# A change to a kernel

A Trainium2 kernel in raw Bass. Each change is traced through the code before it is run; then its result is given, and at the end why.

## The inputs

From the reference program:

~~~python
D_MODEL = 1024
BATCH = 1
SEQ = 256
DEPTH = 2
GRID_W = 64
CTX_LEN = 256
N_MIXERS = 2
N_A_LAYERS = (DEPTH + N_MIXERS - 1) // N_MIXERS
N_B_LAYERS = DEPTH // N_MIXERS
DN_ALPHA = (2.0 * DEPTH) ** 0.25
DN_BETA = (8.0 * DEPTH) ** -0.25
LN_EPS = 1e-5
CHUNK = 128
ROWS_PER_CHUNK = CHUNK // GRID_W
A_WIDTH = D_MODEL
A_HEADS = 8
A_GROUP = A_WIDTH // A_HEADS
GLA_HEADS = 4
GLA_DK = D_MODEL // 2 // GLA_HEADS
GLA_DV = D_MODEL // GLA_HEADS
GLA_QK = GLA_HEADS * GLA_DK
GLA_V = GLA_HEADS * GLA_DV
GLA_GATE_RANK = 16
GLA_TAU = 16.0
GLA_CHUNK = 64
GLA_IN = 2 * GLA_QK + 2 * GLA_V + 2 * GLA_GATE_RANK
PEER_HEADS = 8
PEER_NKEYS = 128
PEER_EXPERTS = PEER_NKEYS * PEER_NKEYS
PEER_QDIM = 128
PEER_HALF = PEER_QDIM // 2
PEER_TOPK = 16
PEER_BLOCK = 128
HEAD_DIM = 64
MIX_WIDTH = D_MODEL
SB_WIDTH = MIX_WIDTH // 2
SB_HEADS = SB_WIDTH // HEAD_DIM
SSM_WIDTH = MIX_WIDTH - SB_WIDTH
SSM_GROUP = 16
SSM_GROUPS = SSM_WIDTH // SSM_GROUP
SSM_STATE = 64
DSA_KV_HEADS = 4
def setup_inputs(seed=0):
    out = dict(first_inputs(seed))
    for name, value in second_inputs(seed + 1).items():
        if name != "x":
            out[name + "_2"] = value
    return out
def setup_inputs(seed=0):
    import zlib
    import numpy as np
    out = dict(_drawn_inputs(seed))
    spreads = {}
    factors = {'ctx': 3.944,
     'c_ctx': 4.432,
     'b_mod': 3.514,
     'a_norm_g': 32.374,
     'a_norm_b': 35.355,
     'a_b_s': 31.085,
     'b_w_gate': 3.197,
     'b_gate_bias': 8.0,
     'b_gn_g': 54.287,
     'ssm_log_dt_2': 47.056,
     'ssm_lam_re_2': 64.0,
     'ssm_lam_im_2': 54.936,
     'ssm_b_re_2': 64.0,
     'ssm_b_im_2': 52.264,
     'ssm_c_re_2': 64.0,
     'ssm_c_im_2': 64.0,
     'ssm_b_glu_2': 49.284}
    for name, (base, spread) in spreads.items():
        noise = np.random.default_rng([zlib.crc32(name.encode()), seed]).standard_normal(out[name].shape)
        drawn = base * np.exp(spread * noise) if base else spread * noise
        out[name] = __import__('jax').numpy.asarray(drawn.astype(out[name].dtype))
    for name, factor in factors.items():
        out[name] = (out[name] * factor).astype(out[name].dtype)
    return out
~~~

## The kernel

This version passes the check below. Parts that the changes do not touch are left out, as marked.

~~~python
from contextlib import ExitStack
import concourse.bass as bass
from concourse import mybir
F32 = mybir.dt.float32
I32 = mybir.dt.int32
U32 = mybir.dt.uint32
ALU = mybir.AluOpType
ACT = mybir.ActivationFunctionType
AX = mybir.AxisListType.X
EPS = 1e-5
ALPHA = 4.0 ** 0.25
NEG = -3.0e38
# ... lines 13 to 41 left out
    def of(self, *name):
        return self.views[self.turn(*name)]
# ... lines 44 to 57 left out
def beats(n):
    for _ in range(n):
        yield
# ... lines 61 to 70 left out
def cut(view, a, p=128, cols=None):
    n = 2048 if cols is None else a * cols
    return view[0:p, 0:n].rearrange("p (a b) -> p a b", a=a)
class Chip:
    def __init__(self, nc, A, out, ctx):
# ... lines 76 to 83 left out
        self.X = sb("X", [128, 4, 1024])
# ... lines 85 to 97 left out
        self.PV = Slots([PSt[:, 4:8, :]])
# ... lines 99 to 146 left out
        BIG, H, X, SC = self.BIG, self.H, self.X, self.SC
# ... lines 148 to 154 left out
        self.c_v = X[:, 2:4, :]
# ... lines 156 to 187 left out
        xr, xi = X[:, 2:4, :].rearrange("p b n -> p (b n)"), BIG[:, 15360:17408]
# ... lines 189 to 199 left out
        self.LG = Slots([X[:, 2, 256 * i:256 * i + 256] for i in range(4)])
        self.PT = Slots([X[:, 3, 256 * i:256 * i + 256] for i in range(4)])
# ... lines 202 to 205 left out
    def rings(self):
        return (self.wide, self.narrow, self.XP, self.PO, self.PV, self.W, self.BC, self.GR, self.MR, self.LINE["a"], self.LINE["b"], self.DG,
                self.RL, self.LG, self.PT, self.UP, self.DOWN, self.RM, self.WB)
    def begin(self, final):
        self.PS, self.side = self.wide, self.W
        for t in self.tallies():
            t.n, t.final = 0, final
        for r in self.rings():
            r.names, r.order, r.loads, r.final = [], r.names, [0] * r.n, final
    def u_early(self, b):
        return self.BIG[:, (b - 2) * 1024:(b - 1) * 1024]
    def v_early(self, b):
        return self.BIG[:, 2048 + (b - 2) * 1024:2048 + (b - 1) * 1024]
    def u_late(self, b):
        return self.H[:, b, :]
    def v_late(self, b):
        return self.BIG[:, 13312 + b * 1024:14336 + b * 1024]
    def u_of(self, late, b):
        return self.u_late(b) if late else self.u_early(b)
    def v_of(self, late, b):
        return self.v_late(b) if late else self.v_early(b)
    def slab_of(self, slab, k):
        return cut(self.W.of(slab, k), 4, cols=self.width.get(slab, 512))
    def both(self, k):
        return self.a_out[:, k, :] if k < 4 else self.s_y[:, k - 4, :]
    def mod_row(self, l, j, st):
        return self.modd[l, st, j * 1024:(j + 1) * 1024]
    def mod_stored(self, l, j):
        n = (12 * l + 2 * j) // 2 + 1
        return (self.stored[0], 16 * n), (self.stored[1], 16 * n)
    def row(self, *name):
        if self.row_from.get(name) == "dma":
            return self.BC.landed(*name)
        return self.act.at("row", *name, 1)
class Engine:
    def __init__(self, chip, eng, done):
        self.m, self.e, self.done, self.seen = chip, eng, done, {}
    def wait_ge(self, *marks):
        for sem, value in marks:
            if value > self.seen.get(sem, 0):
                self.e.wait_ge(sem, value)
                self.seen[sem] = value
    def barrier(self, *name):
        self.done.note("barrier", *name)
        for t in self.m.tallies():
            if t is not self.done:
                self.wait_ge(t.at("barrier", *name))
    def nothing(self, *args, **kw):
        pass
    begin = silu = mod_load = mod_mm = mod_add = mod_store = fetch = spread = load_bc = modulate = nothing
# ... lines 256 to 262 stand in the diff
    sb_scores = sb_logs = sb_beta = sb_sums = sb_weights = sb_outs = ssm_read = glu = sb_gate = out_part = nothing
    norm_block = up = square = load_w2 = down_begin = down = mlp_out = dsa_begin = dsa_index = nothing
    index_heads = score_mask = score_top = score_bias = dsa_products = dsa_scores = dsa_spread = dsa_outs = end = nothing
    def write(self):
        self.m.PS, self.m.side = self.m.wide, self.m.W
        self.begin()
        self.silu()
        run(self.modulation(0, 0, 4))
        run(self.chunk_mlp([2], False))
        self.peer(0, [2, 3, 0, 1], self.late_mixing(),
                  [(set(), self.modulation(1, 0, 4)), (set(), self.modulation(1, 4, 8)), ({2, 3}, self.gla_ctx())])
        rest = self.gla()
        next(rest)
        self.peer(1, [0, 1], rest, [({0}, self.sb(0, 2))])
        self.tail()
        self.end()
    def late_mixing(self):
        yield from self.modulation(0, 10, 2)
        yield from self.chunk_mlp([3, 0, 1], True)
    def modulation(self, l, first, slabs):
        for n in range(first, first + slabs):
            self.mod_load(l, n)
            self.mod_mm(l, n, 0)
            yield from beats(2)
            self.mod_mm(l, n, 4)
            self.mod_add(l, n)
            self.mod_store(l, n)
            yield
    def rows_work(self, slab, blks, lhs, evac, after=(), pace=0, n=512, kts=8):
        for b in blks:
            def pair(k, w):
                return lhs(k, b), w[:, k % 4, 0:n]
            self.mm((slab, b), pair, slab, 0, kts, 128, n, after)
            yield from beats(pace // 2)
            self.mm((slab, b), pair, slab, 1, kts, 128, n, after, b == blks[-1])
            evac((slab, b), b)
            yield from beats(pace - pace // 2)
    def cols_work(self, slab, cols, rhs, evac, after=(), pace=0, n=256, kts=8):
        for i, (c0, c) in enumerate(cols):
            def pair(k, w):
                return w[:, k % 4, c0:c0 + c], rhs(k)
            self.mm((slab, i), pair, slab, 0, kts, c, n, after)
            yield from beats(pace // 2)
            self.mm((slab, i), pair, slab, 1, kts, c, n, after, i == len(cols) - 1)
            evac((slab, i), i)
            yield from beats(pace - pace // 2)
    def flipped(self, tag, blks):
        return [mark for b in blks for mark in (self.m.act.at("flip", tag, b, 0), self.m.dve.at("flip", tag, b, 1))]
    def HT_of(self, k, b):
        return self.m.HT[:, k, b * 128:(b + 1) * 128]
# ... lines 313 to 316 left out
    def modulated(self, use, l, j_shift, j_scale, blks, spread):
        for st in (1, 0):
# ... lines 319 to 321 left out
            scale, shift = ("mod", use, l, j_scale, st), ("mod", use, l, j_shift, st)
            for name, j in ((scale, j_scale), (shift, j_shift)):
                (self.fetch if spread else self.load_bc)(name, self.m.mod_row(l, j, st), self.m.mod_stored(l, j))
            if spread:
                yield from beats(6)
                self.spread(scale)
                yield
                self.spread(shift)
                yield
            for b in own:
                self.modulate(use, scale, shift, b, b == own[-1])
                if spread:
                    yield
    def layer_norm(self, tag, blks, view, gain, shift):
        for i, b in enumerate(blks):
            self.norm((tag, b), view(b), i % 4, self.m.act.at("gelu", *tag))
            yield
            self.row_op(gain, view(b), ALU.mult, b == blks[-1])
            self.row_op(shift, view(b), ALU.add, b == blks[-1])
            yield
    def chunk_mlp(self, blks, late):
# ... lines 343 to 352 left out
        after = self.flipped((use, "h"), blks)
        gain, shift = ("norm_g", use), ("norm_b", use)
        get(gain, A["a_norm_g"][0], ())
        get(shift, A["a_norm_b"][0], ())
# ... lines 357 to 364 left out
        if late:
            self.spread(gain)
            self.spread(shift)
        yield from together(half(0, u), self.layer_norm(("v", use), blks, v, gain, shift))
# ... lines 369 to 375 left out
        yield from beats(2)
# ... lines 377 to 387 left out
        for st in sts:
            if late:
                self.spread(gates[st])
# ... lines 391 to 401 left out
    def prepare(self, l, b, turn, last):
        m, A = self.m, self.m.A
        get = self.fetch if turn else self.load_bc
        gain, shift = ("ln_g", l, 0, b), ("ln_b", l, 0, b)
        scale, move = ("mod", "peer", l, 4, b), ("mod", "peer", l, 3, b)
        get(gain, A["ln_g"][l, 0], ())
        get(shift, A["ln_b"][l, 0], ())
        get(scale, m.mod_row(l, 4, STREAM[b]), m.mod_stored(l, 4))
        get(move, m.mod_row(l, 3, STREAM[b]), m.mod_stored(l, 3))
        self.norm(("peer", l, b), m.X[:, b, :], 0)
        yield from beats(6)
        for name, op in ((gain, ALU.mult), (shift, ALU.add)):
            if turn:
                self.spread(name)
            yield
            self.row_op(name, m.X[:, b, :], op, True)
            yield
        if turn:
            self.spread(scale)
        yield
        if turn:
            self.spread(move)
        self.modulate(("peer", l), scale, move, b, True)
        yield from beats(2)
        self.flip(("peer", l), b, m.H[:, b, :], m.dve.at("modulated", ("peer", l), b))
        yield
        for n in range(2):
            self.queries_mm(l, b, n, turn, last)
            self.query_rows(l, b, n)
            yield from beats(4)
            self.query_flip(l, b, n)
            yield
        self.prepared.add(b)
    def load_queries(self, l, turn):
        for n in range(2):
            self.load_slab(("wq", l, turn, n), self.m.A["p_w_q"][l], n * 512)
    def route(self, l, u, b, h):
        self.route_scores(l, u, b, h)
        yield
        for r in range(2):
            self.route_top(l, u, r, 0)
            yield
            self.route_top(l, u, r, 1)
            yield
        self.route_pairs(l, u)
        yield
        self.route_pick(l, u, 0)
        yield
        self.route_pick(l, u, 1)
        yield
        self.route_which(l, u)
        yield
        self.route_hot(l, u)
        yield
        self.route_index(l, u)
        yield
        self.route_weights(l, u)
# ... lines 459 to 477 stand in the diff
        yield from late
        self.load_queries(l, 1)
        for b in order[1:]:
            yield from self.prepare(l, b, 1, b == order[-1])
        self.done.note("queries", l)
    def others(self, more):
        for needs, work in more:
            while not needs <= self.settled:
                yield
            yield from work
    def peer(self, l, order, late, more):
        m, A = self.m, self.m.A
        self.prepared, self.settled = set(), set()
        units = [(b, h) for b in order for h in range(8)]
        self.load_queries(l, 0)
        run(self.prepare(l, order[0], 0, True))
        self.keys_load(l)
        run(self.route(l, 0, *units[0]))
        self.barrier("peer", l)
        m.PS = m.narrow
        rest, extra, ends = self.prepare_rest(l, order, late), self.others(more), iter(())
        for u in range(len(units) + 1):
            while u + 1 < len(units) and units[u + 1][0] not in self.prepared:
                next(rest)
# ... lines 502 to 509 stand in the diff
                    self.fetch(names[1], A["ln_g"][l, 1], (), "b")
                    self.fetch(names[2], A["ln_b"][l, 1], (), "b")
                self.activate(l, u - 1)
            if u < len(units) and units[u][1] == 0:
                self.hold(l, units[u][0], order)
            for j in range(16):
                if u < len(units):
                    self.u_gather(l, u, j)
# ... lines 518 to 523 stand in the diff
                if u == 0 and len(order) > 2:
                    next(rest, None)
                for back in (ends, rest):
                    if next(back, 0) != 0:
                        break
                else:
                    next(extra, None)
            for _ in nxt:
                pass
            if u and h == 7:
                for _ in ends:
                    pass
                ends = self.finish(l, b, *names)
                next(ends)
        for work in (ends, extra):
            for _ in work:
                pass
        self.barrier("peer done", l)
        m.PS = m.wide
    def gla_gates(self, blks, bT, raw, pace):
        for b in blks:
            for j in range(2):
                self.gate_rows(b, j, raw(b)[:, j * 512:(j + 1) * 512])
                yield from beats(pace)
                self.gate_sums(b, j, raw(b)[:, j * 512:(j + 1) * 512], bT(j, b), b == blks[-1] and j == 1)
                yield from beats(pace)
    def low_rank(self, use, rhs, dst, after, pace):
        wv = self.m.A["b_w_in"][0]
        slab = ("gate_in", use)
        self.load_slab(slab, wv, 3072, 32)
        yield from self.cols_work(slab, [(0, 32)], rhs, lambda name, i: self.evac(
            name, dst, ACT.Copy, self.m.pool.at("tiles", use)), after, pace)
    def gla_ctx(self):
        m, w = self.m, self.m.A["b_w_in"][0]
        yield from self.modulated("ctx", 1, 0, 1, [2, 3], True)
        yield
        for b in (2, 3):
            self.flip("ctx", b, m.H[:, b, :], m.dve.at("modulated", "ctx", b))
            yield
        after = self.flipped("ctx", (2, 3))
        self.tiles("ctx", [t.at("queries", 0) for t in (m.pe, m.act, m.dve)])
        yield from self.low_rank("ctx", self.HT_ctx, m.glT[0:32, 256:512], after, 2)
        self.load_one("wgate ctx", m.A["wgate"], 33)
        yield from self.gla_gates([2, 3], lambda j, b: m.c_bT[:, 4 * j:4 * j + 4, (b - 2) * 128:(b - 1) * 128],
                                  lambda b: m.X[:, b, :], 3)
        self.done.note("ctx gates")
        heads = [(h * 128, 128) for h in range(4)]
        self.load_slab(("b_in", "ctx", 1), w, 512)
        yield from self.cols_work(("b_in", "ctx", 1), heads, self.HT_ctx, lambda name, h: self.evac(
# ... lines 573 to 578 left out
        for h in range(4):
            for j in range(2):
                self.ctx_decay(h, j)
                yield from beats(2)
                self.ctx_flip(h, j)
                yield from beats(2)
# ... lines 585 to 587 left out
    def gla(self):
# ... lines 589 to 591 left out
        self.tiles("lat", ())
# ... lines 593 to 595 left out
        after = self.flipped("lat", (0, 1))
# ... lines 597 to 602 left out
        def projections():
            for i, dst in enumerate((m.l_q, m.l_k)):
                self.load_slab(("b_in", "lat", i), w, i * 512)
                yield from beats(4 * i)
# ... lines 607 to 646 left out
        for b in range(2):
            gain, gate = ("gn_g", b), ("mod", "lat", 1, 2, b)
# ... lines 649 to 651 left out
            get(gain, m.A["b_gn_g"][0], ())
            get(gate, m.mod_row(1, 2, 0), m.mod_stored(1, 2))
            if b:
                yield from beats(5)
# ... lines 656 to 660 left out
            if b:
                self.spread(gain)
            self.group_gate(b, gain)
            if b:
                yield from beats(2)
            self.flip("Y", b, m.l_Y[:, b, :], m.dve.at("gated Y", b))
            if b:
                self.spread(gate)
            yield from self.mixer_out(("b_out", b), m.A["b_w_out"][0], {0: gate}, [b], self.flipped("Y", [b]), 4 * b)
# ... lines 670 to 695 left out
    def columns(self, slab, rhs, dst, after, pace=1):
        for i in range(4):
            self.column(slab, i, rhs, dst, after)
            yield from beats(pace)
# ... lines 700 to 703 left out
    def sb(self, b, pace):
# ... lines 705 to 709 left out
        self.flip(("sb", b), b, m.X[:, b, :], m.dve.at("settled", 1, b))
        after = self.flipped(("sb", b), [b])
        yield from beats(pace)
# ... lines 713 to 730 left out
        yield from beats(pace)
        yield from self.out_and_norm(("sb_out", b), b, (m.A["ln_mix_g_2"][0], m.A["ln_mix_b_2"][0]), m.both,
                                     [m.act.at("sbo", b, 7), m.dve.at("sb gated", b)])
    def state_space(self, b, pace):
# ... lines 735 to 739 left out
        for n in range(1 - b, 16):
            self.local_scan(b, n)
            yield from beats(pace)
# ... lines 743 to 746 left out
        for n in range(15):
            self.spread_scan(b, n)
            yield from beats(pace)
    def attention(self, b, q, k, v, pace):
# ... lines 751 to 759 left out
        for g in range(2):
# ... lines 761 to 765 left out
            yield from beats(2 * pace)
            self.sb_beta(b, g)
            yield from beats(2 * pace)
# ... lines 769 to 773 left out
            yield from beats(2 * pace)
# ... lines 775 to 778 left out
    def out_and_norm(self, tag, b, rows, lhs, after):
        m = self.m
        w = m.A["sb_ssm_w_out_2" if tag[0] == "sb_out" else "dsa_w_out_2"][0]
        gain, shift = (*tag, "g"), (*tag, "b")
        self.load_bc(gain, rows[0], ())
        self.load_bc(shift, rows[1], ())
# ... lines 785 to 790 left out
        self.norm_block(tag, b, gain, shift)
    def mlp(self, l, b):
        m, tag = self.m, ("mlp", l, b)
        self.flip(tag, 2, m.X[:, b, :])
        after = self.flipped(tag, [2])
# ... lines 796 to 803 left out
        gain, shift = (*tag, "g"), (*tag, "b")
        self.load_bc(gain, m.A["ln_ffn_g_2"][l], ())
        self.load_bc(shift, m.A["ln_ffn_b_2"][l], ())
# ... lines 807 to 812 left out
        self.norm_block(tag, b, gain, shift)
    def dsa(self, b):
        m = self.m
        self.flip(("dsa", b), b, m.X[:, b, :])
# ... lines 817 to 845 left out
    def dsa_project(self, b):
        m, w = self.m, self.m.A["dsa_w"]
        for n, dst in ((2, m.d_k[:, :, b * 128:(b + 1) * 128]), (0, m.d_q[:, 0:4, :]), (1, m.d_q[:, 4:8, :])):
            self.side_slab(("dsa", b, n), w, n * 512)
            yield from beats(2)
            yield from self.columns(("dsa", b, n), self.block_of(b), dst, ())
class Tensor(Engine):
# ... lines 853 to 865 left out
    def spread(self, name, lines="a"):
        m = self.m
        ring = m.LINE[lines]
        r, line = ring.turn(*name), ring.of(*name)
        for n in range(2):
            ps = m.PS.take("row", *name, n)
            self.wait_ge(ring.landed(*name), *m.PS.emptied("row", *name, n))
            self.e.matmul(ps, m.ones[32 * r:32 * r + 1, :], line[:, n * 512:(n + 1) * 512], start=True,
                          stop=True).then_inc(*self.done("row", *name, n))
        ring.free(name, self.done.last())
# ... lines 876 to 884 left out
    def mm(self, name, pair, slab, part, kts, p, n, after, last=False):
# ... lines 886 to 940 left out
    def block_begin(self, l, b):
        m = self.m
        m.PV.take(l, b)
        self.wait_ge(*m.PV.emptied(l, b))
    def v_sum(self, l, u, j, b, h):
        m = self.m
        pv = m.PV.of(l, b)
        self.wait_ge(m.act.at("diagonal", l, u, j + 1), m.GR.landed("v", l, u, j), m.GR.landed("v", l, u, j + 1))
        for n in range(2):
            for i in range(2):
                row, dg = m.GR.of("v", l, u, j + i), m.DG.of(l, u, j + i)
                for r in range(2):
                    p = slice(64 * r, 64 * r + 64)
                    mm = self.e.matmul(pv[64 * i:64 * i + 64, 2 * r + n, :], dg[p, :],
# ... lines 955 to 962 left out
    def gate_rows(self, b, j, gs):
        m, use = self.m, "ctx" if b > 1 else "lat"
        ps = m.PS.take("gate", b, j)
        self.wait_ge(m.act.at("evac", ("gate_in", use), 0), m.W.landed(f"wgate {use}"), m.pool.at("tiles", use),
                     *m.PS.emptied("gate", b, j))
        w = cut(m.W.of(f"wgate {use}"), 2, 33, 512)
        self.e.matmul(ps, m.glT[:, b * 128:(b + 1) * 128], w[:, j, :], start=True, stop=True).then_inc(
            *self.done("gate", b, j))
        if b % 2 and j:
            m.W.free((f"wgate {use}",), self.done.last())
    def gate_sums(self, b, j, gs, bT, last):
        m, use = self.m, "ctx" if b > 1 else "lat"
        ps = m.PS.take("gsum", b, j)
        self.wait_ge(m.dve.at("gate", b, j), *m.PS.emptied("gsum", b, j))
# ... lines 977 to 1196 left out
        self.wait_ge(m.dve.at("softmax", b, h), *m.PS.emptied("p", b, h))
        for sk in range(b + 1):
            mm = self.e.transpose(ps[:, sk * 128:(sk + 1) * 128], lg[:, sk * 128:(sk + 1) * 128], m.ident[:, :])
        mm.then_inc(*self.done("p", b, h))
        m.LG.free((b, h), self.done.last())
    def dsa_outs(self, b, h):
        m, kv = self.m, h // 4
        r = slice(64 * (h % 2), 64 * (h % 2) + 64)
        ps, pt = m.PS.take("o", b, h), m.PT.of(b, h)
        self.wait_ge(m.act.at("p", b, h), *m.PS.emptied("o", b, h))
        for sk in range(b + 1):
            mm = self.e.matmul(ps[r, 0:128], m.d_v[:, sk, kv * 64:(kv + 1) * 64], pt[:, sk * 128:(sk + 1) * 128],
                               start=sk == 0, stop=sk == b)
        mm.then_inc(*self.done("o", b, h))
        m.PT.free((b, h), self.done.last())
class Scalar(Engine):
    def begin(self):
        self.wait_ge(self.m.pool.at("constants"))
    def silu(self):
        m = self.m
        self.wait_ge((m.once["cT"], 16))
        self.e.activation(m.scS[:, :, :], m.scT[:, :, :], ACT.Sigmoid).then_inc(*self.done("silu"))
    def mod_store(self, l, n):
        m, at = self.m, (12 * l + n) % 2
        self.wait_ge(m.dve.at("mod", l, n))
        self.e.dma_start(m.modd[l, :, n * 512:(n + 1) * 512], m.MR.of(l, n)).then_inc(m.stored[at], 16)
        m.MR.free((l, n), (m.stored[at], 16 * ((12 * l + n) // 2 + 1)))
    def spread(self, name, lines="a"):
        m = self.m
        view = m.BC.of(*name)
        self.wait_ge(*m.BC.emptied(*name))
        for n in range(2):
            self.wait_ge(m.pe.at("row", *name, n))
            self.e.activation(view[:, n * 512:(n + 1) * 512], m.PS.of("row", *name, n), ACT.Copy).then_inc(
                *self.done("row", *name, n))
            m.PS.free(("row", *name, n), self.done.last())
    def flip(self, tag, b, src, *after):
        m = self.m
        self.wait_ge(m.pe.at("flip", tag, b, 0))
        self.e.activation(m.HT[:, 0:4, b * 128:(b + 1) * 128],
                          m.PS.of("flip", tag, b, 0).rearrange("p (a b) -> p a b", a=4), ACT.Copy).then_inc(
            *self.done("flip", tag, b, 0))
        m.PS.free(("flip", tag, b, 0), self.done.last())
    def evac(self, name, dst, func, *after, by=0):
        m = self.m
        if by:
            return
        p, n = dst.shape[0], dst.shape[1]
        self.wait_ge(m.pe.at("mm", *name), *after)
# ... lines 1246 to 1251 stand in the diff
    def query_rows(self, l, b, n):
        m = self.m
        self.wait_ge(m.pe.at("q", l, b, n), m.dve.at("modulated", ("peer", l), b))
        self.e.activation(m.SC[:, n * 512:(n + 1) * 512], m.PS.of("q", l, b, n), ACT.Copy).then_inc(
            *self.done("qrow", l, b, n))
        m.PS.free(("q", l, b, n), self.done.last())
    def query_flip(self, l, b, n):
        m = self.m
        self.wait_ge(m.pe.at("qf", l, b, n))
        self.e.activation(m.QT[:, b, 4 * n:4 * n + 4, :], m.PS.of("qf", l, b, n).rearrange("p (h t) -> p h t", h=4),
                          ACT.Copy).then_inc(*self.done("QT", l, b, n))
        m.PS.free(("qf", l, b, n), self.done.last())
    def keys_load(self, l):
        m = self.m
        self.e.dma_start(m.kbd[0:64, 0:128], m.A["keysT"][l, 0]).then_inc(m.once[f"keys{l}a"], 16)
        self.e.dma_start(m.kbd[64:128, 128:256], m.A["keysT"][l, 1]).then_inc(m.once[f"keys{l}b"], 16)
    def route_scores(self, l, u, b, h):
        m = self.m
        self.wait_ge(m.pe.at("route", l, u))
        if u > 1:
            self.wait_ge(m.dve.at("halves", l, u - 2))
        self.e.activation(m.SCU[:, u % 2, :], m.PS.of("route", l, u)[:, 0:256], ACT.Copy).then_inc(
            *self.done("route", l, u))
        m.PS.free(("route", l, u), self.done.last())
    def route_index(self, l, u):
        m = self.m
        w = m.WT[:, u % 4, :]
        self.wait_ge(m.dve.at("logits", l, u))
        self.e.activation(w, w, ACT.Exp, accum_out=m.sums[:, 0:1]).then_inc(*self.done("route exp", l, u))
    def hold(self, l, b, order):
        m = self.m
        xp = m.XP.take(l, b)
        for n in range(2):
            self.wait_ge(m.dve.at("modulated", ("peer", l), b), *m.XP.emptied(l, b))
            self.e.activation(xp[:, n, :], m.H[:, b, n * 512:n * 512 + 512], ACT.Copy).then_inc(*self.done("held", l, b))
    def activate(self, l, u):
        m = self.m
        av = m.ACTV[:, u % 4, :]
        self.wait_ge(m.dve.at("dot", l, u, 15))
        self.e.activation(av, av, ACT.Gelu_apprx_tanh).then_inc(*self.done("gelu", l, u))
    def v_sum(self, l, u, j, b, h):
        m = self.m
        for i in (j, j + 1):
            dg = m.DG.take(l, u, i)
# ... lines 1296 to 1302 stand in the diff
        self.e.activation(m.tmp[0:64, n, :], pv[64:128, n, :], ACT.Copy).then_inc(*self.done())
        self.e.activation(m.tmp[64:128, n, :], pv[0:64, 2 + n, :], ACT.Copy).then_inc(*self.done("fold", l, b, n))
    def gate_rows(self, b, j, gs):
        m = self.m
        self.wait_ge(m.pe.at("gate", b, j), self.done.last())
        if b > 1:
            self.wait_ge(m.dve.at("modulated", "ctx", 3))
        self.e.activation(gs, m.PS.of("gate", b, j), ACT.Abs).then_inc(*self.done())
        self.wait_ge(self.done.last())
        self.e.activation(gs, gs, ACT.Exp, scale=-1.0).then_inc(*self.done())
        self.wait_ge(self.done.last())
        self.e.activation(gs, gs, ACT.Ln, bias=1.0).then_inc(*self.done("softplus", b, j))
    def gate_sums(self, b, j, gs, bT, last):
        m = self.m
        self.wait_ge(m.pe.at("gsum", b, j))
        self.e.activation(bT, m.PS.of("gsum", b, j).rearrange("p (h t) -> p h t", h=4), ACT.Copy,
                          scale=1.0 / 16.0).then_inc(*self.done("gsum", b, j))
        m.PS.free(("gsum", b, j), self.done.last())
    def ctx_decay(self, h, j):
        m = self.m
        self.wait_ge(m.dve.at("ctx decay", h, j))
        self.e.activation(m.c_KD, m.c_KD, ACT.Exp).then_inc(*self.done("ctx decay", h, j))
        b3 = m.c_bT[:, 4 * j + h, :].rearrange("p (c t) -> p c t", t=64)
        self.e.activation(m.ctxdc[:, :], b3[:, :, 0 if j else 63], ACT.Exp).then_inc(*self.done("ctx dc", h, j))
    def ctx_flip(self, h, j):
        m = self.m
        self.wait_ge(m.pe.at("ctx kd", h, j))
        self.e.activation(m.c_KE, m.PS.of("kd", h, j)[:, 0:256].rearrange("p (b t) -> p b t", b=2),
                          ACT.Copy).then_inc(*self.done("ctx ke", h, j))
        m.PS.free(("kd", h, j), self.done.last())
    def lat_decay(self, h, j):
        m, i = self.m, (h % 2) * 2 + j
        bt = m.l_bT[:, 4 * j + h, :]
        b3 = bt.rearrange("p (c t) -> p c t", t=64)
        self.wait_ge(m.dve.at("lat decay", h, j))
        self.e.activation(m.l_KD[:, j, :], m.l_KD[:, j, :], ACT.Exp).then_inc(*self.done("lat decay", h, j))
        self.e.activation(m.l_EB[:, j, :], bt, ACT.Exp).then_inc(*self.done("grow", h, j))
        self.e.activation(m.l_EN[:, j, :], bt, ACT.Exp, scale=-1.0).then_inc(*self.done("shrink", h, j))
        self.e.activation(m.l_dcs[:, i, :], b3[:, :, 0 if j else 63], ACT.Exp).then_inc(*self.done("decays", h, j))
    def lat_flip(self, h, j):
        m, i = self.m, (h % 2) * 2 + j
        self.wait_ge(m.pe.at("lat kd", h, j))
        self.e.activation(m.l_KE[:, i, :, :], m.PS.of("lkd", h, j)[:, 0:256].rearrange("p (b t) -> p b t", b=2),
                          ACT.Copy).then_inc(*self.done("lat ke", h, j))
        m.PS.free(("lkd", h, j), self.done.last())
    def read_state(self, h):
        m = self.m
        po, hv = m.PO.of("chain", h), slice(h * 256, (h + 1) * 256)
        self.wait_ge(m.pe.at("inter", h, 1, 3))
        self.e.activation(m.l_Y[:, :, hv], po[:, :, 0:256], ACT.Copy).then_inc(*self.done("chain", h))
# ... lines 1353 to 1433 left out
    def norm_block(self, tag, b, gain, shift):
        self.norm((tag, b), None, 2 + b)
# ... lines 1436 to 1457 left out
        self.e.activation(rl[:, 0:n], m.PS.of("rel", b, h)[:, 0:n], ACT.Relu).then_inc(*self.done("rel", b, h))
        m.PS.free(("rel", b, h), self.done.last())
    def dsa_scores(self, b, h):
        m = self.m
        lg = m.LG.of(b, h)[:, 0:128 * b + 128]
        self.wait_ge(m.dve.at("row max", b, h))
        self.e.activation(lg, lg, ACT.Exp, bias=m.d_nm[:, h:h + 1], accum_out=m.d_nm[:, 16 + h:17 + h]).then_inc(
            *self.done("exp", b, h))
    def dsa_spread(self, b, h):
        m, n = self.m, 128 * b + 128
        pt = m.PT.take(b, h)
        self.wait_ge(m.pe.at("p", b, h), *m.PT.emptied(b, h))
        self.e.activation(pt[:, 0:n], m.PS.of("p", b, h)[:, 0:n], ACT.Copy).then_inc(*self.done("p", b, h))
        m.PS.free(("p", b, h), self.done.last())
    def dsa_outs(self, b, h):
        m = self.m
        r = slice(64 * (h % 2), 64 * (h % 2) + 64)
        self.wait_ge(m.pe.at("o", b, h))
        self.e.activation(m.d_out[r, h // 2, :], m.PS.of("o", b, h)[r, 0:128], ACT.Copy).then_inc(
            *self.done("dsa out", b, h))
        m.PS.free(("o", b, h), self.done.last())
class Vector(Engine):
    def begin(self):
        m = self.m
        self.wait_ge(m.pool.at("constants"), (m.once["x"], 16), (m.once["ctx"], 16))
    def silu(self):
        m = self.m
        self.e.tensor_tensor(m.twin[:, :], m.ident[:, 0:64], m.ident[:, 64:128], ALU.add).then_inc(*self.done("twin"))
        self.wait_ge(m.act.at("silu"))
        self.e.tensor_tensor(m.scS[:, :, :], m.scS[:, :, :], m.scT[:, :, :], ALU.mult).then_inc(*self.done("silu"))
    def mod_add(self, l, n):
        m = self.m
        row = m.MR.of(l, n)
        self.wait_ge(m.pe.at("mod", l, n, 4), m.MR.landed(l, n))
        self.e.tensor_tensor(row, row, m.PS.of("mod", l, n)[0:2, :], ALU.add).then_inc(*self.done("mod", l, n))
        m.PS.free(("mod", l, n), self.done.last())
    def flip(self, tag, b, src, *after):
        m = self.m
        self.wait_ge(m.pe.at("flip", tag, b, 1))
        self.e.tensor_copy(m.HT[:, 4:8, b * 128:(b + 1) * 128],
                           m.PS.of("flip", tag, b, 1).rearrange("p (a b) -> p a b", a=4)).then_inc(
            *self.done("flip", tag, b, 1))
        m.PS.free(("flip", tag, b, 1), self.done.last())
    def evac(self, name, dst, func, *after, by=0):
        m = self.m
        if not by:
            return
        p, n = dst.shape[0], dst.shape[1]
        self.wait_ge(m.pe.at("mm", *name), *after)
# ... lines 1507 to 1512 stand in the diff
            e.bn_stats(m.stat[:, i, 6 * n:6 * n + 6], x[:, n * 512:(n + 1) * 512]).then_inc(*self.done())
        self.wait_ge(self.done.last())
# ... lines 1515 to 1520 stand in the diff
        e.tensor_scalar(x, x, m.mv[:, i, 0:1], m.rs[:, i:i + 1], ALU.subtract, ALU.mult).then_inc(
            *self.done("normed", *name))
    def row_op(self, row, x, op, last):
        m = self.m
        self.wait_ge(m.row(*row), self.done.last())
        self.e.tensor_tensor(x, x, m.BC.of(*row), op).then_inc(*self.done())
        if last:
            m.BC.free(row, self.done.last())
    def modulate(self, use, scale, shift, b, last):
        m = self.m
        self.wait_ge(m.row(*scale), self.done.last())
        self.e.scalar_tensor_tensor(m.H[:, b, :], m.BC.of(*scale), 1.0, m.X[:, b, :], ALU.add, ALU.mult).then_inc(
            *self.done())
        self.wait_ge(m.row(*shift), self.done.last())
        self.e.tensor_tensor(m.H[:, b, :], m.H[:, b, :], m.BC.of(*shift), ALU.add).then_inc(
            *self.done("modulated", use, b))
        if last:
            m.BC.free(scale, self.done.last())
            m.BC.free(shift, self.done.last())
    def spatial_gate(self, use, b, hh, u):
        m = self.m
        ps = m.PS.of("spatial", use, b, hh)
        for j in range(4):
            h = 4 * hh + j
            us = u[:, h * 128:(h + 1) * 128]
            self.wait_ge(m.pe.at("spatial", use, b, hh), (m.once["bs"], 16), m.act.at("gelu", "u", use),
                         self.done.last())
# ... lines 1548 to 1558 stand in the diff
            self.wait_ge(m.act.at("fold", l, b, n), m.pe.at("block sum", l, b))
            self.e.tensor_tensor(t, t, pv[p, 2 * r + n, :], ALU.add).then_inc(*self.done("folded", l, b, n))
        if n:
            m.PV.free((l, b), self.done.last())
    def gated_add(self, name, b, n0, gate, last):
        m = self.m
        xs, t = m.X[:, b, n0:n0 + 512], m.tmp[:, n0 // 512, :]
        self.wait_ge(m.row(*gate), self.done.last())
        if name[0] == "sum":
            self.e.tensor_tensor(t, t, m.BC.of(*gate)[:, n0:n0 + 512], ALU.mult).then_inc(*self.done())
        else:
            self.wait_ge(m.pe.at("mm", *name))
            self.e.tensor_tensor(t, m.PS.of("mm", *name), m.BC.of(*gate)[:, n0:n0 + 512], ALU.mult).then_inc(
                *self.done())
            m.PS.free(("mm", *name), self.done.last())
        if last:
            m.BC.free(gate, self.done.last())
        self.wait_ge(self.done.last())
        self.e.scalar_tensor_tensor(xs, xs, ALPHA, t, ALU.mult, ALU.add).then_inc(*self.done("added", *name))
    def route_top(self, l, u, r, part):
        m, e = self.m, self.e
        sc = m.SCU[:, u % 2, r * 128:(r + 1) * 128]
        top, where = m.V16[:, r, 8 * part:8 * part + 8], m.I16[:, r, 8 * part:8 * part + 8]
        self.wait_ge(m.act.at("route", l, u), self.done.last())
        e.max(top, sc).then_inc(*self.done())
        self.wait_ge(self.done.last())
        e.max_index(where, top, sc).then_inc(*self.done("halves", l, u))
        if not part:
            self.wait_ge(self.done.last())
            e.match_replace(sc, top, sc, NEG).then_inc(*self.done())
    def route_pairs(self, l, u):
        m, e = self.m, self.e
        self.wait_ge(self.done.last())
        e.tensor_copy(m.I16f[:, :, :], m.I16[:, :, :]).then_inc(*self.done())
        self.wait_ge(self.done.last())
        e.tensor_tensor(m.cand[:, :].rearrange("p (a b) -> p a b", a=16),
                        m.V16[:, 0, :].unsqueeze(2).to_broadcast([128, 16, 16]),
                        m.V16[:, 1, :].unsqueeze(1).to_broadcast([128, 16, 16]), ALU.add).then_inc(*self.done())
        self.wait_ge(self.done.last())
        e.max(m.T16[:, 0:8], m.cand[:, :]).then_inc(*self.done())
    def route_pick(self, l, u, part):
        m, e = self.m, self.e
        top, where = m.T16[:, 8 * part:8 * part + 8], m.P16[:, 8 * part:8 * part + 8]
        if part:
            self.wait_ge(self.done.last())
            e.max(top, m.cand[:, :]).then_inc(*self.done())
        self.wait_ge(self.done.last())
        e.max_index(where, top, m.cand[:, :]).then_inc(*self.done())
        if not part:
# ... lines 1608 to 1649 left out
    def u_dot(self, l, u, j, b):
# ... lines 1651 to 1657 left out
    def activate(self, l, u):
# ... lines 1659 to 1662 left out
    def gate_rows(self, b, j, gs):
        m = self.m
        ps = m.PS.of("gate", b, j)
        self.wait_ge(m.act.at("softplus", b, j), self.done.last())
        self.e.scalar_tensor_tensor(gs, ps, 0.0, gs, ALU.min, ALU.subtract).then_inc(*self.done("gate", b, j))
        m.PS.free(("gate", b, j), self.done.last())
# ... lines 1669 to 1760 left out
    def group_gate(self, b, gain):
        m = self.m
        self.wait_ge(m.row(*gain), self.done.last())
        self.e.tensor_tensor(m.l_Y[:, b, :], m.l_Y[:, b, :], m.BC.of(*gain), ALU.mult).then_inc(*self.done())
        m.BC.free(gain, self.done.last())
# ... lines 1766 to 1901 left out
    def out_part(self, tag, b, n, k0, lhs, after):
# ... lines 1903 to 1905 left out
        xs = m.X[:, b, n * 512:(n + 1) * 512]
# ... lines 1907 to 1909 left out
    def norm_block(self, tag, b, gain, shift):
        self.norm((tag, b), self.m.X[:, b, :], 2 + b)
        self.row_op(gain, self.m.X[:, b, :], ALU.mult, True)
        self.row_op(shift, self.m.X[:, b, :], ALU.add, True)
# ... lines 1914 to 1920 left out
    def mlp_out(self, l, b):
        m = self.m
        for n in range(2):
            xs = m.X[:, b, n * 512:(n + 1) * 512]
# ... lines 1925 to 1968 left out
class Pool(Engine):
# ... lines 1970 to 1978 left out
    def u_gather(self, l, u, j):
        self.gather("u", l, u, j)
    def v_gather(self, l, u, j):
# ... lines 1982 to 1988 left out
    def tiles(self, use, after):
# ... lines 1990 to 1999 left out
        e.memset(m.SC[32:33, 256:768], 1.0).then_inc(*self.done("tiles", use))
# ... lines 2001 to 2014 left out
        self.e.dma_start(cut(view, 4, cols=n), w.rearrange("(k p) n -> p k n", p=128)[:, k:k + 4, n0:n0 + n]).then_inc(
            *m.WB.landing(slab, k // 4))
# ... lines 2017 to 2050 left out
class Sync(Engine):
    def begin(self):
        m, A = self.m, self.m.A
        self.e.dma_start(m.X[:, 0:2, :], A["x"][0].rearrange("(b p) d -> p b d", p=128)).then_inc(m.once["x"], 16)
        self.e.dma_start(m.X[:, 2:4, :], A["ctx"][0].rearrange("(b p) d -> p b d", p=128)).then_inc(m.once["ctx"], 16)
# ... lines 2056 to 2062 left out
        self.e.dma_start(cut(view, 4, cols=n), w.rearrange("(k p) n -> p k n", p=128)[:, k:k + 4, n0:n0 + n]).then_inc(
            *m.W.landing(*name))
# ... lines 2065 to 2088 left out
    def fetch(self, name, row, after, lines="a"):
# ... lines 2090 to 2114 left out
    def end(self):
        m = self.m
        for b in range(2):
            self.wait_ge(m.dve.at("normed block", ("mlp", 1, b)))
            self.e.dma_start(m.out[0, b * 128:(b + 1) * 128, :], m.X[:, b, :]).then_inc(m.once["out"], 16)
# ... lines 2120 to 2185 left out
def kernel(**inputs):
# ... lines 2187 to 2192 left out
    for name, a in layout(inputs).items():
        arrays[f"in_{name}_dram"] = a
        args[name] = nc.dram_tensor(f"in_{name}_dram", a.shape, _mybir.dt.from_np(a.dtype), kind="ExternalInput").ap()
# ... lines 2196 to 2200 left out
~~~

## The check

Each version is built for the chip and then run in the instruction-level simulator with its race detector on. The run must end, and the outputs must be finite and agree with the reference within bounds. A version can fail by a data race, a semaphore race, a deadlock, NaN or inf, wrong values, a read of memory that it has not written, or a refusal by the build. The simulator fills memory that was never written with NaN and refuses most reads of bytes that still belong to an earlier tile.

## Change 1, to the kernel above

~~~diff
--- before.py
+++ after.py
@@ -256,7 +256,7 @@
     flip = load_slab = load_one = mm = evac = norm = row_op = spatial_mm = spatial_gate = gated_add = nothing
     queries_mm = query_rows = query_flip = keys_load = route_scores = route_top = route_pairs = nothing
     route_pick = route_which = route_hot = route_index = route_weights = block_begin = hold = nothing
-    activate = u_gather = v_gather = u_dot = v_sum = fold = tiles = gate_rows = gate_sums = nothing
+    activate = u_gather = v_gather = u_dot = v_sum = fold = fold_begin = norm_begin = norm_end = tiles = gate_rows = gate_sums = nothing
     ctx_decay = ctx_flip = ctx_state = lat_begin = lat_decay = lat_flip = lat_scaled = lat_scores = nothing
     intra = inter = read_state = group_norm = group_scale = group_gate = state_begin = coefficients = drive = nothing
     power = local_scan = carry_scan = spread_scan = column = row_part = side_half = side_one = nothing
@@ -459,19 +459,23 @@
     def finish(self, l, b, gate, gain, shift):
         m = self.m
         for n in range(2):
+            self.fold_begin(l, b, n)
+        self.spread(gate, "b")
+        yield from beats(2)
+        for n in range(2):
             self.fold(l, b, n)
-        self.spread(gate, "b")
         yield
         for n in range(2):
             self.gated_add(("sum", l, b, n), b, n * 512, gate, n == 1)
-        yield
-        self.norm(("ffn", l, b), m.X[:, b, :], 0)
-        yield
-        for name, op in ((gain, ALU.mult), (shift, ALU.add)):
-            self.spread(name, "b")
-            yield
-            self.row_op(name, m.X[:, b, :], op, True)
-            yield
+        yield from beats(2)
+        self.norm_begin(("ffn", l, b), m.X[:, b, :], 0)
+        self.spread(gain, "b")
+        yield from beats(2)
+        self.norm_end(("ffn", l, b), m.X[:, b, :], 0)
+        self.row_op(gain, m.X[:, b, :], ALU.mult, True)
+        self.spread(shift, "b")
+        yield from beats(2)
+        self.row_op(shift, m.X[:, b, :], ALU.add, True)
         self.done.note("settled", l, b)
         self.settled.add(b)
     def prepare_rest(self, l, order, late):
@@ -502,8 +506,6 @@
             nxt = self.route(l, u + 1, *units[u + 1]) if u + 1 < len(units) else iter(())
             if u:
                 b, h = units[u - 1]
-                if h == 0:
-                    self.block_begin(l, b)
                 if h == 7:
                     names = ("mod", "peer", l, 5, b), ("ln_g", l, 1, b), ("ln_b", l, 1, b)
                     self.fetch(names[0], m.mod_row(l, 5, STREAM[b]), m.mod_stored(l, 5), "b")
@@ -518,6 +520,8 @@
                     self.u_dot(l, u, j, units[u][0])
                 if u:
                     self.v_gather(l, u - 1, j)
+                    if h == 0 and j == 1:
+                        self.block_begin(l, b)
                     if j % 2:
                         self.v_sum(l, u - 1, j - 1, b, h)
                 next(nxt, None)
@@ -1246,6 +1250,8 @@
         self.e.activation(dst, m.PS.of("mm", *name)[0:p, 0:n], func).then_inc(*self.done("evac", *name))
         m.PS.free(("mm", *name), self.done.last())
     def norm(self, name, x, i, *after):
+        self.norm_begin(name, x, i)
+    def norm_begin(self, name, x, i, *after):
         m = self.m
         self.wait_ge(m.dve.at("var", *name))
         self.e.activation(m.sd[:, i:i + 1], m.mv[:, i, 1:2], ACT.Sqrt).then_inc(*self.done("sd", *name))
@@ -1296,7 +1302,7 @@
             self.wait_ge(m.dve.at("active", l, u), m.dve.at("twin"), *m.DG.emptied(l, u, i))
             self.e.activation(dg[:, :], m.twin[:, :], ACT.Copy, scale=m.ACTV[:, u % 4, i:i + 1]).then_inc(
                 *self.done("diagonal", l, u, i))
-    def fold(self, l, b, n):
+    def fold_begin(self, l, b, n):
         m = self.m
         pv = m.PV.of(l, b)
         self.wait_ge(m.pe.at("block sum", l, b), m.dve.at("tmp free", l, b))
@@ -1507,6 +1513,9 @@
         self.e.tensor_copy(dst, m.PS.of("mm", *name)[0:p, 0:n]).then_inc(*self.done("evac", *name))
         m.PS.free(("mm", *name), self.done.last())
     def norm(self, name, x, i, *after):
+        self.norm_begin(name, x, i, *after)
+        self.norm_end(name, x, i)
+    def norm_begin(self, name, x, i, *after):
         m, e = self.m, self.e
         for n in range(2):
             self.wait_ge(self.done.last(), *after)
@@ -1515,6 +1524,8 @@
         e.bn_aggr(m.mv[:, i, :], m.stat[:, i, 0:12]).then_inc(*self.done())
         self.wait_ge(self.done.last())
         e.tensor_scalar(m.mv[:, i, 1:2], m.mv[:, i, 1:2], EPS, None, ALU.add).then_inc(*self.done("var", *name))
+    def norm_end(self, name, x, i):
+        m, e = self.m, self.e
         self.wait_ge(m.act.at("sd", *name), self.done.last())
         e.reciprocal(m.rs[:, i:i + 1], m.sd[:, i:i + 1]).then_inc(*self.done())
         self.wait_ge(self.done.last())
@@ -1548,11 +1559,12 @@
             self.e.scalar_tensor_tensor(us, ps[:, j * 128:(j + 1) * 128], m.bs[:, h:h + 1], us, ALU.add,
                                         ALU.mult).then_inc(*self.done("gated", use, b, hh))
         m.PS.free(("spatial", use, b, hh), self.done.last())
-    def fold(self, l, b, n):
-        m = self.m
-        pv = m.PV.of(l, b)
+    def fold_begin(self, l, b, n):
         if not n:
             self.done.note("tmp free", l, b)
+    def fold(self, l, b, n):
+        m = self.m
+        pv = m.PV.of(l, b)
         for r in range(2):
             p = slice(64 * r, 64 * r + 64)
             t = m.tmp[p, n, :]
~~~

### Trace

1. The hunks in order.
   - 256: adds no-op `fold_begin`, `norm_begin` and `norm_end` on `Engine`.
   - 459: `finish` is reordered, touching `tmp`, `PV`, `BC`, column 0 of `stat`/`mv`/`sd`/`rs`, and the yields.
   - 502 and 518: `block_begin` moves from before the j loop to j == 1.
   - 1246: Scalar `norm` delegates to `norm_begin`.
   - 1296: Scalar `fold` becomes `fold_begin`.
   - 1507 and 1515: Vector `norm` is split after "var".
   - 1548: the "tmp free" note moves to Vector `fold_begin`.

2. Names. Vector `norm` calls `norm_begin(name, x, i, *after)` and then `norm_end(name, x, i)`, giving the same instructions as before. Scalar `norm` passes three arguments, and `norm_block` hands it `None` for x, which the Sqrt never reads. Scalar has no `fold` or `norm_end` now and inherits `nothing`. Vector `fold_begin` uses only `self.done`; `fold` defines its own `m` and `pv`. Nothing is undefined.

3. Beat numbers. Take layer 0, where the first block's last unit is 7. At u = 8, h == 7, so `finish` starts after the j loop. `next(ends)` there emits both `fold_begin` calls and the gate spread, then stops at the first beat.
   - u = 9: j = 0 second beat, j = 1 folds, j = 2 gated adds.
   - j = 4: `norm_begin` and the gain spread.
   - j = 6: `norm_end`, gain multiply, shift spread.
   - j = 8: shift add and "settled".

   Nine yields fit in sixteen.

4. Does other generator work slip between the split halves and reuse `tmp` or column 0? `prepare` calls `self.norm(..., 0)`, and late work uses `gated_add`, which writes `tmp`. The loop `for back in (ends, rest)` breaks when `next(back, 0)` returns None, and a bare yield returns None. So `rest` and `extra` do not advance until `ends` is exhausted at j = 8. The other call, `while ... units[u + 1][0] not in self.prepared: next(rest)`, tests units[10] at u = 9; that block was already required at u = 7 for units[8]. Calls at u == 0 meet an empty `ends`. The final finish is drained whole. No interleaving occurs.

5. Can DVE work of unit 9 spoil `tmp` while it is live? It is live from the end of u = 8 to j = 2. The DVE runs `activate`, `u_dot` for j = 0 to 2, and `route_top` twice. `route_top` writes V16, I16 and SCU only. The bodies of `u_dot` and `activate` are left out, but both already ran between the old fold and the old gated add at j = 0, with `tmp` live. Their operands do not change, so the longer span adds no new kind of access.

6. ACT writes to `tmp`. Scalar `fold_begin` waits `m.pe.at("block sum", l, b), m.dve.at("tmp free", l, b)`. The note is taken at n = 0, before the fold instructions, at the DVE count covering every earlier gated add. The second call needs no new note, because nothing on the DVE touches `tmp` between the two calls. The DVE `fold` waits `m.act.at("fold", l, b, n)` before adding, and `gated_add` waits `self.done.last()`. Write, add and read are ordered.

7. PSUM banks. ACT n = 0 reads PV banks 0 (partitions 64-127) and 2 (0-63); n = 1 reads 1 and 3. DVE n = 0 reads 0 (partitions 0-63) and 2 (64-127), which can overlap ACT's n = 1, but those are other banks. The Trainium skill's PSUM page says engines collide only within one bank and 32-partition quadrant. DVE n = 1 reads 1 and 3 after "fold" for n = 1. Clean.

8. PE reusing PV. `block_begin` takes the single slot and waits `m.PV.emptied`, freed by the DVE after fold n = 1. It now sits at j == 1, inside `if u`, and before `v_sum(l, u - 1, 0, b, h)` in the same trip. Every v_sum into the new block therefore follows it, and the free follows ACT's last PV read through the wait on "fold". Neither overwrite nor missed take.

9. Does this make a cycle? At u = 9 PE stops at j = 1 until DVE fold n = 1, which the DVE issues at j = 1 after `u_dot` j = 0, 1 and one `route_top`.
   - `route_top` needs the ACT copy of unit 10's scores, at j = 0. Its PE matmul is also emitted at j = 0, before the block.
   - ACT before that copy does `fold_begin` (block sum of unit 7, already emitted by PE), the gate spread (PE rows emitted at the end of u = 8), and `activate` (dots of unit 8, earlier on the DVE). None waits for the new block.
   - `u_dot(9, 1)` needs the gather sequence u(9,0), v(8,0), u(9,1). PE needs v(8,0) and v(8,1) resident together, with u(9,1) gathered between them, so GR has at least three slots. With three, u(9,1) replaces v(7,15), whose v_sum PE emitted in u = 8. More slots reach further back.

   PE's wait is met without anything behind it. The first block has no previous owner.

10. Row rings. Order remains gate, gain, shift. Gain is spread after the gated add frees gate in the trace; shift after the gain multiply frees gain. ACT's gain spread at j = 4 follows its Sqrt, which waits for "var" issued on the DVE just before. The DVE's `norm_end` at j = 6 needs "sd" and the gain row, both emitted on ACT at j = 4. PE emits that row at j = 4, after the blocked point resolved at j = 1. `spread` waits `m.BC.emptied` and PE waits `m.PS.emptied`, so early emission overwrites nothing. No loop here either.

11. The split norm. "sd" is ordered by `m.act.at("sd", *name), self.done.last()` in `norm_end`. ACT waits "var" before reading mv, so it also follows the previous reciprocal's read of sd column 0. `mv[:, 0]` survives j = 4 to 6, since step 4 excludes other norms and `route_top` and `route_pairs` do not name it. The last subtract-multiply waits for the reciprocal, and `row_op` waits `done.last()`. The arithmetic and its order are unchanged.

12. "settled". The note follows the shift add directly, so its count covers it; `settled.add(b)` is at the same trace point on every engine. Users of X blocks 2 and 3 in `gla_ctx` start only afterwards.

13. Weighing. No fault is certain on any schedule. The riskiest new access is PE's first v_sum into PV after the delayed fold; `self.wait_ge(*m.PV.emptied(l, b))` closes it, and step 9 shows that wait can be met. The remaining doubt is left-out DVE bodies over the longer life of `tmp` and mv column 0. The forecast is a pass.

Verdict before the run: it passes the check (chance of passing: 88 in 100).

### Result

The version passed the check. It also gave the right result on a Trainium2 chip.

## Why change 1 passed

A near version deadlocked:

~~~text
DeadlockException: Deadlock detected!
simulate(): machine quiescent with 17 timeline(s) still parked — deadlock:
  core 0 I-12475: parked on SemWait { wait: SyncWait { sync_type: semaphore, id: 101, ant_name: Some("act_done"), wait_mode: sem_ge_imm, wait_value: Some(258), wait_reg: None }, receive_overhead_ns: 11 }
  core 0 I-1466: parked on SemWait { wait: SyncWait { sync_type: semaphore, id: 102, ant_name: Some("dve_done"), wait_mode: sem_ge_imm, wait_value: Some(596), wait_reg: None }, receive_overhead_ns: 12 }
[cut]
~~~

From that version to this one:

~~~diff
--- before.py
+++ after.py
@@ -507,6 +507,4 @@
             if u:
                 b, h = units[u - 1]
-                if h == 0:
-                    self.block_begin(l, b)
                 if h == 7:
                     names = ("mod", "peer", l, 5, b), ("ln_g", l, 1, b), ("ln_b", l, 1, b)
@@ -523,4 +521,6 @@
                 if u:
                     self.v_gather(l, u - 1, j)
+                    if h == 0 and j == 1:
+                        self.block_begin(l, b)
                     if j % 2:
                         self.v_sum(l, u - 1, j - 1, b, h)
~~~

The delicate place is the first `v_sum` into the single `PV` slot after `finish` postponed the folds. At u = 9, PE's `self.wait_ge(*m.PV.emptied(l, b))` waits for Vector `fold` at n = 1. That fold is issued at j = 1, behind one `route_top` for unit 10, which waits `m.act.at("route", l, u)`. ACT's copy waits `m.pe.at("route", l, u)`, and PE traces that matmul at j = 0.

`if h == 0 and j == 1:` puts `block_begin` behind the route matmul and still ahead of the first `v_sum`. The near version called it under `if h == 0:` at the top of the unit. PE then stops before its route matmul, ACT gets no scores, the DVE stops in `route_top`, and the fold that would free `PV` is never issued.

The message fits. The wait on `dve_done` for 596 is likely PE in `block_begin`; the wait on `act_done` for 258 is likely the DVE in `route_top`. It prints no engine for I-12475 or I-1466. Before change 1 the early `block_begin` was protected because `next(ends)` issued both folds at the end of u = 8. The rule comes from the code: an engine must not wait on its queue ahead of work the awaited engine needs before it issues the awaited release.

The trace in hindsight. The forecast was right. Step 9 decided it: it placed the route matmul at j = 0, the block at j = 1 and the fold behind one `route_top`, the cycle the near version closes. Recounted: nine yields, one spent at the end of u = 8 and eight at j = 0 to 7, so the last part runs at j = 8. With three `GR` slots, u(9,1) does replace v(7,15). Step 11 leaves out `route_pick`, which also runs at j = 6 before `norm_end`; its printed lines write only T16 and P16. Steps 5, 9 and 10 leaned on left-out bodies: `u_dot`, `activate`, the gathers and the ring class. The passing run settles step 13's doubt over `tmp` and mv column 0 for the simulated case; the chip run separately gave the right result.

To carry over. When a release such as a PSUM fold is issued later in an interleaved trace, list what its engine must finish first, and check that the engine waiting for the release issues its own contribution to that work before the wait.
